# A change to a kernel

A Trainium2 kernel in Tile for eight cores. Each change is traced through the code before it is run; then its result is given, and at the end why.

## The inputs

From the reference program:

~~~python
D_MODEL = 1024
BATCH = 1
SEQ = 1024
DEPTH = 2
N_A_LAYERS = DEPTH // 2
N_B_LAYERS = DEPTH - N_A_LAYERS
CHUNK = 128
GMLP_WIDTH = 2 * D_MODEL
GMLP_GROUPS = 8
N_HEADS = 16
HEAD_DIM = D_MODEL // N_HEADS
D_FF = 4 * D_MODEL
Q_BLOCK = 128
MOD_INIT = 0.5
EPS = 1e-6
kernel_name = "yoco_gmlp_stickbreaking_hybrid"
_drawn_inputs = setup_float32
def setup_float32(seed: int = 0) -> dict:
    key = jax.random.key(0)
    ks = jax.random.split(key, 20)
    D = D_MODEL
    W = GMLP_WIDTH
    def nrm(k, shape, s):
        return jax.random.normal(k, shape, jnp.float32) * s
    return {
        "x": nrm(ks[0], (BATCH, SEQ, D), 1.0),
        "c": nrm(ks[1], (BATCH, D), 1.0),
        "mod_w": nrm(ks[2], (DEPTH, D, 6 * D), MOD_INIT * D ** -0.5),
        "mod_b": nrm(ks[3], (DEPTH, 6 * D), 0.02),
        "norm_g": 1.0 + nrm(ks[4], (DEPTH, 2, D), 0.02),
        "mlp_w_up": nrm(ks[5], (DEPTH, D, D_FF), D ** -0.5),
        "mlp_w_down": nrm(ks[6], (DEPTH, D_FF, D), D_FF ** -0.5),
        "a_w_in": nrm(ks[7], (N_A_LAYERS, D, 2 * W), D ** -0.5),
        "a_v_norm_g": 1.0 + nrm(ks[8], (N_A_LAYERS, W), 0.02),
        "a_w_spatial": nrm(ks[9], (N_A_LAYERS, GMLP_GROUPS, CHUNK, CHUNK), CHUNK ** -0.5),
        "a_b_spatial": 1.0 + nrm(ks[10], (N_A_LAYERS, GMLP_GROUPS, CHUNK), 0.02),
        "a_w_out": nrm(ks[11], (N_A_LAYERS, W, D), W ** -0.5),
        "kv_mod_w": nrm(ks[12], (D, 2 * D), MOD_INIT * D ** -0.5),
        "kv_mod_b": nrm(ks[13], (2 * D,), 0.02),
        "kv_norm_g": 1.0 + nrm(ks[14], (D,), 0.02),
        "kv_w": nrm(ks[15], (D, 2 * D), D ** -0.5),
        "k_norm_g": 1.0 + nrm(ks[16], (HEAD_DIM,), 0.02),
        "b_w_q": nrm(ks[17], (N_B_LAYERS, D, D), D ** -0.5),
        "q_norm_g": 1.0 + nrm(ks[18], (N_B_LAYERS, HEAD_DIM), 0.02),
        "b_w_out": nrm(ks[19], (N_B_LAYERS, D, D), D ** -0.5),
    }
def setup_float32(seed=0):
    import zlib
    import numpy as np
    out = dict(_drawn_inputs(seed))
    spreads = {}
    factors = {'norm_g': 2.775,
     'a_v_norm_g': 8.0,
     'a_b_spatial': 7.583,
     'kv_mod_b': 6.496,
     'kv_norm_g': 8.0,
     'k_norm_g': 8.0,
     'q_norm_g': 8.0}
    for name, (base, spread) in spreads.items():
        noise = np.random.default_rng([zlib.crc32(name.encode()), seed]).standard_normal(out[name].shape)
        drawn = base * np.exp(spread * noise) if base else spread * noise
        out[name] = __import__('jax').numpy.asarray(drawn.astype(out[name].dtype))
    for name, factor in factors.items():
        out[name] = (out[name] * factor).astype(out[name].dtype)
    return out
def setup_inputs():
    return {k: jnp.asarray(v).astype(jnp.bfloat16) for k, v in setup_float32(0).items()}
~~~

## The kernel

This version passes the check below. Parts that the changes do not touch are left out, as marked.

~~~python
from contextlib import ExitStack
import concourse.bass as bass
from concourse import mybir
from concourse.masks import make_identity
ACT = mybir.ActivationFunctionType
ALU = mybir.AluOpType
ENG = mybir.EngineType
BF = mybir.dt.bfloat16
F16 = mybir.dt.float16
F32 = mybir.dt.float32
G = [list(range(8))]
EPS = 1e-6
NEG = -1e30
ALL8 = ("core_a", "core_b", "hbm")
def input_shard_spec():
    return {
        "mlp_w_up": (None, None, ALL8),
        "mlp_w_down": (None, ALL8, None),
        "a_w_spatial": (None, ALL8, None, None),
        "a_b_spatial": (None, ALL8, None),
        "a_v_norm_g": (None, ALL8),
        "a_w_out": (None, ALL8, None),
        "b_w_q": (None, None, ALL8),
        "b_w_out": (None, ALL8, None),
    }
def kernel(tc, ins, outs):
    nc = tc.nc
    out = outs[0]
    pid = nc.sync.partition_id()
    with ExitStack() as es:
        const = es.enter_context(tc.sbuf_pool(name="const", bufs=1))
        wp = es.enter_context(tc.sbuf_pool(name="wp", bufs=1))
        act = es.enter_context(tc.sbuf_pool(name="act", bufs=2))
        mwp_stack = ExitStack()
        mwp = mwp_stack.enter_context(tc.sbuf_pool(name="mwp", bufs=1))
        pp = es.enter_context(tc.psum_pool(name="pp", bufs=4))
        pa = es.enter_context(tc.psum_pool(name="pa", bufs=2))
        def dep(inst, on, sync):
            kind = mybir.DependencyClass.Sync if sync else mybir.DependencyClass.NoSync
            tc.add_manual_dep(inst.ins, on.ins.name,
                              mybir.DependencyInfo(kind, mybir.DependencyReason.DATA), reason="order")
        def rows128(ap):
            return ap.rearrange("(k p) -> k p", p=128)
        def kp(ap):
            return ap.rearrange("(k p) c -> p k c", p=128)
        mw, modb = {}, {}
        def load_mod(i, src, bsrc, n, off, gate=None, pool=mwp, tag=None):
            mw[i] = pool.tile([128, 8, 128 * n], BF, name=f"mw{i}", tag=tag or f"mw{i}")
            modb[i] = const.tile([8, 128], BF, name=f"modb{i}")
            d = nc.sync.dma_start(out=mw[i][:], in_=kp(src)[:, :, bass.ds(pid * (128 * n) + off, 128 * n)])
# ... lines 51 to 87 stand in the diff
        w_out = wp.tile([128, 2, 1024], BF, name="w_out")
        def load_up(l, gate):
            if l == 1:
                up[l] = wp.tile([128, 8, 512], BF, name=f"up{l}")
            dep(nc.sync.dma_start(out=up[l][:], in_=kp(ins["mlp_w_up"][l, :, :])), gate, True)
        def load_dn(l, gate):
            if l == 1:
# ... lines 95 to 108 stand in the diff
        make_identity(nc, ident[:])
        ident16 = const.tile([128, 128], F16, name="ident16")
        onesD = const.tile([128, 128], BF, name="onesD")
        nc.vector.memset(onesD[:], 1.0 / 1024)
        bones = const.tile([128, 128], BF, name="bones")
        nc.vector.memset(bones[:], 0.0)
        for e in range(2):
            nc.vector.memset(bones[64 * e:64 * e + 64, 64 * e:64 * e + 64], 1.0 / 64)
        def mask(name, dt, op, fill, base, cm):
            t = const.tile([128, 128], dt, name=name)
            nc.gpsimd.memset(t[:], 0.0 if fill else 1.0)
            nc.gpsimd.affine_select(out=t[:], in_=t[:], compare_op=op, fill=fill, base=base,
# ... lines 121 to 125 left out
        keep = mask("keep", F16, ALU.is_gt, 0.0, 0, -1)
        nc.gpsimd.tensor_copy(ident16[:], ident[:])
        epsb = const.tile([128, 1], F32, name="epsb")
        nc.vector.memset(epsb[:], EPS)
        def ps_mm(dtype=F32, shape=(128, 512)):
            return pp.tile(list(shape), dtype, name="mm")
        def exchange(dst, src, stream, **word):
            reducing = "reduce" in word
            with tc.collective(replica_groups=G, shared_outs=[dst], shared_ins=[src] if reducing else [],
                               sems=1, stream=stream) as cc:
                inc = cc.remote_dma_broadcast_einops(dst, src, remote_sem=cc.sems[0], **word)
                cc.wait_inc(cc.sems[0], inc, acquire=[dst], acquire_for_writing=[src] if reducing else [])
            return cc.last_trigger
        def allgather(dst, src, stream):
            return exchange(dst, src, stream, repeat="R p f -> S p R f")
        def rscatter(dst, src, stream):
            return exchange(dst, src, stream, reduce="R p (S a) f -> S p (a f)", op=ALU.add, sizes={"S": 8})
        def alltoall(dst, src, stream):
            return exchange(dst, src, stream, rearrange="R p S f -> S p R f")
        def rsqrt(dst, src, scale, w):
            x = act.tile([128, 64], F32, name="rx")[:, 0:w]
            nc.vector.tensor_scalar(x, src, scale, EPS, ALU.mult, ALU.add)
            i = act.tile([128, 64], mybir.dt.int32, name="ri")[:, 0:w]
            nc.vector.tensor_scalar(i, x.bitcast(mybir.dt.int32), 1, None, ALU.arith_shift_right)
            nc.vector.tensor_scalar(i, i, -1.0, 1597463007.0, ALU.mult, ALU.add)
            y = i.bitcast(F32)
            t = act.tile([128, 64], F32, name="rt")[:, 0:w]
            for it in range(3):
                nc.vector.tensor_tensor(t, y, y, ALU.mult)
# ... lines 155 to 173 stand in the diff
            return a[:]
        xT = []
        pending = {0: [], 1: []}
        def absorb(h):
            for kind, t, k0, nk in pending[h]:
                x = xT[h][:, k0:k0 + nk, :].rearrange("p k f -> p (k f)")
                if kind == "fold":
                    nc.vector.tensor_tensor(x, x, t, ALU.add)
                else:
                    ps = ps_mm()
                    for r in range(8):
# ... lines 185 to 205 stand in the diff
                nc.vector.tensor_tensor(own[:], xa[:], s.unsqueeze(2).to_broadcast([128, 8, 64]), ALU.add)
            every = act.tile([128, 8, 512], BF, name="nall")
            trig = allgather(every[:], own[:].rearrange("p k f -> p (k f)"), "AB"[h])
            return every, trig
        cnt = [0]
        def evict_scaled(dst, ps, g, dve_every=2):
            cnt[0] += 1
            if cnt[0] % dve_every:
                nc.scalar.activation(dst, ps, ACT.Copy, scale=g)
            else:
                nc.vector.tensor_scalar(dst, ps, g, None, ALU.mult)
        def rf(t):
            return t.rearrange("p (r f) -> p r f", r=8)
        def project(h, lhs, rhss, gate, pieces=1, a2a=False, hooks={}):
# ... lines 220 to 222 left out
            if a2a:
                recvs = act.tile([128, pieces, 8, 64 * nk], BF, name="recv", tag="hT", bufs=1)
            for k in range(8):
                if k % nk == 0:
                    part = parts[:, k // nk, :, :]
                ps = ps_mm()
# ... lines 229 to 231 left out
                evict_scaled(part[:, :, 64 * kk:64 * kk + 64], rf(ps[:]), gate[:, k:k + 1])
# ... lines 233 to 236 left out
                    else:
                        red = act.tile([128, 64 * nk], BF, name=f"red{nk}")
                        red = red[:]
                        trig = rscatter(red, part, "AB"[h])
                    pending[h].append(("a2a" if a2a else "fold", red, k - kk, nk))
                if k in hooks:
                    hooks[k]()
            return trig
        def mlp(h, l, every, gate, hooks={}, **kw):
            hid = act.tile([128, 4, 512], BF, name="hid")
            for i in range(4):
                ps = ps_mm()
# ... lines 249 to 275 stand in the diff
            vss = mwp.tile([128, 4], F32, name="vss", bufs=2)
            for n2 in range(2):
                ps = ps_mm()
                for n in (2 * n2, 2 * n2 + 1):
                    o = ps[:, 256 * (n % 2):256 * (n % 2) + 256]
                    for k in range(8):
                        nc.tensor.matmul(o, hT[:, k, 128 * n:128 * n + 128], w_in[:, k, 256:512],
                                         start=(k == 0), stop=(k == 7))
                nc.scalar.activation(vg[:, 2 * n2:2 * n2 + 2, :].rearrange("p a b -> p (a b)"), ps[:], ACT.Gelu)
                for n in (2 * n2, 2 * n2 + 1):
                    sq = mwp.tile([128, 256], BF, name="vsq", bufs=2)
                    if n % 2:
                        nc.scalar.activation(sq[:], vg[:, n, :], ACT.Square, accum_out=vss[:, n:n + 1])
                    else:
                        nc.vector.scalar_tensor_tensor(sq[:], vg[:, n, :], 1.0, vg[:, n, :], ALU.mult, ALU.mult,
                                                       accum_out=vss[:, n:n + 1])
            vse = mwp.tile([128, 8, 4], F32, name="vse", bufs=2)
            trig = allgather(vse[:], vss[:], "s")
            gs[h] = dict(vg=vg, vse=vse, hT=hT, u=mwp.tile([128, 2, 512], BF, name="u", bufs=2),
                         uz=mwp.tile([128, 2, 512], BF, name="uz", bufs=2))
            return trig
        def gmlp_u(h, i):
            g = gs[h]
            ps = ps_mm()
            for k in range(8):
# ... lines 301 to 314 stand in the diff
                    nc.tensor.matmul(ps[:, 128 * n:128 * n + 128], g["vg"][:, n, 128 * i:128 * i + 128],
                                     wsn[:, n, :], start=True, stop=True)
                z = mwp.tile([128, 4, 128], F32, name="zg", bufs=2)
                nc.vector.scalar_tensor_tensor(z[:], ps[:].rearrange("p (n t) -> p n t", n=4),
                                               vecs2[:, 8 + i:9 + i],
                                               bsp[:].unsqueeze(1).to_broadcast([128, 4, 128]),
                                               ALU.mult, ALU.add)
                nc.vector.tensor_tensor(g["uz"][:, i, :], z[:].rearrange("p n t -> p (n t)"), g["u"][:, i, :], ALU.mult)
        def gmlp_out(h, **kw):
            uz = gs[h]["uz"]
            return project(h, lambda i, k: w_out[:, i, 128 * k:128 * k + 128], [uz[:, i, :] for i in range(2)],
                           g1_0, **kw)
        qT = const.tile([128, 1024], BF, name="qT")
        kT = const.tile([128, 1024], BF, name="kT")
        vT = const.tile([128, 1032], F32, name="vT")
# ... lines 330 to 372 stand in the diff
            sps = [mwp.tile([128, 8, 512], BF, name=f"sp{e}", tag=("mw1", "sp1")[e]) for e in range(2)]
            for e, j in order:
                c0 = max(0, (j - 4 * h) * 128)
                diag = j >= 4 * h
                z = pa.tile([128, 512], F32, name="az", bufs=3)
                nc.tensor.matmul(z[:, c0:512], kT[64 * e:64 * e + 64, 128 * j:128 * j + 128],
                                 qT[64 * e:64 * e + 64, 512 * h + c0:512 * h + 512],
                                 start=True, stop=not diag)
                if diag:
# ... lines 382 to 389 stand in the diff
            def av(e, j):
                c0, wt = wts.pop((e, j))
                nc.tensor.matmul(po[64 * e:64 * e + 64, c0:512], dv[:, j, 64 * e:64 * e + 64], wt[:, c0:512],
                                 start=(j == nj - 1), stop=(j == 0), skip_group_check=True)
            for n, (e, j) in enumerate(order):
                c0 = max(0, (j - 4 * h) * 128)
                diag = j >= 4 * h
                if j < nj - 1:
                    cp = max(0, (j + 1 - 4 * h) * 128)
                    nc.tensor.matmul(acc[e][:, cp:512], tric[:], sp[e, j + 1][:, cp:512], start=False, stop=False,
                                     skip_group_check=True)
                nc.tensor.matmul(acc[e][:, c0:512], tri[:], sp[e, j][:, c0:512], start=(j == nj - 1), stop=(j == 0),
                                 skip_group_check=True)
                if n >= 2:
                    av(*order[n - 2])
                wt = act.tile([128, 512], F16, name="wt", bufs=4)
                nc.scalar.activation(wt[:, c0:512], acc[e][:, c0:512], ACT.Exp, scale=-1.0)
                if diag:
                    nc.vector.tensor_tensor(wt[:, c0:c0 + 128], wt[:, c0:c0 + 128], keep[:], ALU.mult)
                wts[e, j] = (c0, wt)
            av(*order[-2])
            av(*order[-1])
            oT = act.tile([128, 512], BF, name="oT")
            nc.vector.tensor_tensor(oT[:], po[:], vT[:, 512 * h + 7:512 * h + 519], ALU.add)
            return project(h, lambda i, k: wo[:, k, :], [oT[:]], g1_1)
        def final(h):
            for q in range(2):
                mine = [p for p in pending[h] if p[3] == 4 and p[2] == 4 * q]
                if mine:
                    rest = [p for p in pending[h] if p not in mine]
                    pending[h] = mine
                    absorb(h)
                    pending[h] = rest
                else:
                    absorb(h)
                xb = act.tile([128, 4, 64], BF, name="xb")
                nc.vector.tensor_copy(xb[:], xT[h][:, 4 * q:4 * q + 4, :])
                rows = act.tile([64, 512], BF, name="rows")
                ps = ps_mm(BF, (64, 512))
                for k in range(4):
                    nc.tensor.transpose(ps[:, 128 * k:128 * k + 128], xb[:, k, :], ident[:])
                nc.vector.tensor_copy(rows[:], ps[:])
                fin = act.tile([64, 8, 512], BF, name="fin", tag="nall")
                allgather(fin[:], rows[:], "AB"[h])
# ... lines 434 to 490 stand in the diff
            nc.vector.tensor_copy(wsT[:], wps[:])
            nc.gpsimd.affine_select(out=wsT[:], in_=wsT[:], compare_op=ALU.is_ge, fill=0.0, base=0,
# ... lines 493 to 545 stand in the diff
~~~

## The check

Each version is built for the chip and then run in the instruction-level simulator with its race detector on. The run must end, and the outputs must be finite and agree with the reference within bounds. A version can fail by a data race, a semaphore race, a deadlock, NaN or inf, wrong values, a read of memory that it has not written, or a refusal by the build. The simulator fills memory that was never written with NaN and refuses most reads of bytes that still belong to an earlier tile. Tile gives a tile its slot at its first write; tiles of one tag take their slots in the order in which the code first writes them, while other ready work may be reordered; a deadlock over slots is found when the kernel is built. The race detector takes semaphore waits and drains, with what follows from them, as order. Queue order serves between TensorE's matmuls and transposes, except in the row-tile case below; on another engine it does not order a compute instruction's write after an earlier compute instruction's read, whatever the distance. It also counts as data races, when nothing orders them, two engines on one PSUM bank and 32-partition quadrant, reads included; two matmuls from different row tiles of one tiling mode into one bank and quadrant; and two Pool instructions in which different Q7 cores both read or both write the same 16 partitions, the cores being counted from each operand's start partition. A wait on an engine's compute instruction covers its earlier compute instructions. Most reads of SBUF or PSUM bytes last written under another tensor's name are refused, padding included.

## Change 1, to the kernel above

~~~diff
--- before.py
+++ after.py
@@ -51,37 +51,24 @@
             if gate is not None:
                 dep(d, gate, True)
             nc.sync.dma_start(out=modb[i][0:n, :], in_=rows128(bsrc[bass.ds(pid * (128 * n) + off, 128 * n)]))
-        vec = const.tile([64, 128], BF, name="vec")
-        nc.vector.memset(vec[:], 0.0)
+        cvec = const.tile([8, 128], BF, name="cvec")
+        vec = const.tile([32, 128], BF, name="vec")
+        vec2 = const.tile([32, 128], BF, name="vec2")
         xrow = act.tile([128, 4, 1024], BF, name="xrow", tag="hk", bufs=1)
-        nc.scalar.dma_start(out=vec[0:8, :], in_=rows128(ins["c"][0, :]))
-        load_mod(0, ins["mod_w"][0, :, :], ins["mod_b"][0, :], 2, 0)
-        for n in range(2):
-            nc.scalar.dma_start(out=xrow[:, 2 * n:2 * n + 2, :],
-                                in_=ins["x"][0, 256 * n:256 * n + 256, :].rearrange("(n p) d -> p n d", p=128))
-        nc.scalar.dma_start(out=vec[8:40, :], in_=rows128(ins["norm_g"][:, :, :].flatten()))
         xr = const.tile([128, 1024], BF, name="xr")
-        for h in (1, 0):
-            nc.sync.dma_start(out=xr[64 * h:64 * h + 64, :],
-                              in_=ins["x"][0, bass.ds(pid * 64 + 512 * h, 64), :])
         w_in = wp.tile([128, 8, 512], BF, name="w_in")
         w_in_d = kp(ins["a_w_in"][0, :, :])
-        for s in (1, 0):
-            nc.sync.dma_start(out=w_in[:, :, 256 * s:256 * s + 256],
-                              in_=w_in_d[:, :, bass.ds(pid * 256 + 2048 * s, 256)])
         ws = const.tile([128, 128], BF, name="ws")
-        nc.sync.dma_start(out=ws[:], in_=ins["a_w_spatial"][0, 0, :, :])
         bsp = const.tile([128, 128], BF, name="bsp")
-        nc.sync.dma_start(out=bsp[:], in_=ins["a_b_spatial"][0, 0, :].partition_broadcast(128))
-        vec2 = const.tile([64, 128], BF, name="vec2")
+        def load_x(eng, n):
+            eng.dma_start(out=xrow[:, 2 * n:2 * n + 2, :],
+                          in_=ins["x"][0, 256 * n:256 * n + 256, :].rearrange("(n p) d -> p n d", p=128))
+        nc.scalar.dma_start(out=cvec[:], in_=rows128(ins["c"][0, :]))
+        load_x(nc.scalar, 0)
+        nc.scalar.dma_start(out=vec[:], in_=rows128(ins["norm_g"][:, :, :].flatten()))
         nc.vector.memset(vec2[:], 0.0)
-        nc.sync.dma_start(out=vec2[0:8, :], in_=rows128(ins["kv_norm_g"][:]))
-        nc.sync.dma_start(out=vec2[8:10, :], in_=rows128(ins["a_v_norm_g"][0, :]))
-        for e in range(2):
-            nc.sync.dma_start(out=vec2[10:11, 64 * e:64 * e + 64], in_=ins["k_norm_g"][:].unsqueeze(0))
-            nc.sync.dma_start(out=vec2[11:12, 64 * e:64 * e + 64], in_=ins["q_norm_g"][:, :])
         up, dn = {}, {}
-        wq = wkv = wo = None
+        wqkv = wo = None
         for l in range(1):
             up[l] = wp.tile([128, 8, 512], BF, name=f"up{l}")
             dn[l] = wp.tile([128, 4, 1024], BF, name=f"dn{l}")
@@ -95,14 +82,13 @@
                 dn[l] = wp.tile([128, 4, 1024], BF, name=f"dn{l}")
             dep(nc.sync.dma_start(out=dn[l][:], in_=kp(ins["mlp_w_down"][l, :, :])), gate, True)
         def load_qkv(gate):
-            nonlocal wq, wkv, wo
+            nonlocal wqkv, wo
             w = wp.tile([128, 8, 512], BF, name="wqkvo", tag="w_in")
-            wq, wkv = w[:, :, 384:512], w[:, :, 0:256]
-            wo = w[:, :, 256:384]
-            dep(nc.sync.dma_start(out=wq, in_=kp(ins["b_w_q"][0, :, :])), gate, True)
+            wqkv, wo = w[:, :, 0:384], w[:, :, 384:512]
+            dep(nc.sync.dma_start(out=w[:, :, 256:384], in_=kp(ins["b_w_q"][0, :, :])), gate, True)
             kvd = kp(ins["kv_w"][:, :])
             for s in range(2):
-                nc.sync.dma_start(out=wkv[:, :, 128 * s:128 * s + 128],
+                nc.sync.dma_start(out=w[:, :, 128 * s:128 * s + 128],
                                   in_=kvd[:, :, bass.ds(pid * 128 + 1024 * s, 128)])
             nc.sync.dma_start(out=wo, in_=ins["b_w_out"][0, :, :].rearrange("p (k c) -> p k c", k=8))
         ident = const.tile([128, 128], BF, name="ident")
@@ -155,19 +141,36 @@
                 nc.vector.scalar_tensor_tensor(t, t, -0.5, x, ALU.mult, ALU.mult)
                 y2 = dst if it == 2 else y
                 nc.vector.scalar_tensor_tensor(y2, t, 1.5, y, ALU.add, ALU.mult)
-        def gemv(i, n):
+        def gemv(*groups):
+            tot = sum(n for _, n in groups)
+            i0 = groups[0][0]
             ps = ps_mm(F32, (128, 8))
-            for b in range(n):
-                for k in range(8):
-                    nc.tensor.matmul(ps[:, b:b + 1], mw[i][:, k, 128 * b:128 * b + 128], cT[:, k:k + 1],
-                                     start=(k == 0), stop=False)
-                nc.tensor.matmul(ps[:, b:b + 1], modb[i][0:n, :], ident[0:n, b:b + 1], start=False, stop=True)
-            mine = const.tile([128, n], F32, name=f"mm_{i}")
-            nc.vector.tensor_copy(mine[:], ps[:, 0:n])
-            every = const.tile([128, 8, n], F32, name=f"me_{i}")
+            o = 0
+            for i, n in groups:
+                for b in range(n):
+                    for k in range(8):
+                        nc.tensor.matmul(ps[:, o + b:o + b + 1], mw[i][:, k, 128 * b:128 * b + 128], cT[:, k:k + 1],
+                                         start=(k == 0), stop=False)
+                    nc.tensor.matmul(ps[:, o + b:o + b + 1], modb[i][0:n, :], ident[0:n, b:b + 1],
+                                     start=False, stop=True)
+                o += n
+            mine = const.tile([128, tot], F32, name=f"mm_{i0}")
+            nc.vector.tensor_copy(mine[:], ps[:, 0:tot])
+            every = const.tile([128, 8, tot], F32, name=f"me_{i0}")
             allgather(every[:], mine[:], "s")
-            flat = every[:].rearrange("p r b -> p (r b)")
-            return [flat[:, 8 * v:8 * v + 8] for v in range(n)]
+            def vectors():
+                res, o = [], 0
+                for i, n in groups:
+                    if len(groups) == 1:
+                        flat = every[:].rearrange("p r b -> p (r b)")
+                    else:
+                        t = const.tile([128, 8, n], F32, name=f"mv_{i}")
+                        nc.vector.tensor_copy(t[:], every[:, :, o:o + n])
+                        flat = t[:].rearrange("p r b -> p (r b)")
+                    res += [flat[:, 8 * v:8 * v + 8] for v in range(n)]
+                    o += n
+                return res
+            return vectors
         def scaled(dst_name, sc, g):
             a = const.tile([128, 8], F32, name=dst_name)
             nc.vector.scalar_tensor_tensor(a[:], sc, 1.0, g, ALU.add, ALU.mult)
@@ -185,21 +188,29 @@
                         nc.tensor.matmul(ps[:, 0:64 * nk], ident[:], t[:, r, :], start=(r == 0), stop=(r == 7))
                     nc.vector.tensor_tensor(x, x, ps[:, 0:64 * nk], ALU.add)
             pending[h] = []
-        def norm(h, a=None, s=None):
+        def rsqrt_act(dst, src, scale):
+            nc.scalar.activation(dst, src, ACT.Ln, scale=scale, bias=epsb[:])
+            nc.scalar.activation(dst, dst, ACT.Exp, scale=-0.5)
+        nst = {}
+        def norm_a(h, a=None):
             absorb(h)
             sq = act.tile([128, 8, 64], BF, name="nsq", bufs=1)
             nc.scalar.activation(sq[:], xT[h][:], ACT.Square)
+            xa = None
             if a is not None:
                 xa = act.tile([128, 8, 64], F32, name="nxa", bufs=1)
                 nc.vector.tensor_tensor(xa[:], xT[h][:], a.unsqueeze(2).to_broadcast([128, 8, 64]), ALU.mult)
+            nst[h] = sq, xa
+        def norm_b(h, s=None):
+            sq, xa = nst[h]
             ps = ps_mm(F32, (128, 64))
             for k in range(8):
                 nc.tensor.matmul(ps[:], onesD[:], sq[:, k, :], start=(k == 0), stop=(k == 7))
             rstd = act.tile([128, 64], F32, name="nrstd")
-            rsqrt(rstd[:], ps[:], 1.0, 64)
+            rsqrt_act(rstd[:], ps[:], 1.0)
             rb = rstd[:].unsqueeze(1).to_broadcast([128, 8, 64])
             own = act.tile([128, 8, 64], BF, name="nown")
-            if a is None:
+            if s is None:
                 nc.vector.tensor_tensor(own[:], xT[h][:], rb, ALU.mult)
             else:
                 nc.vector.tensor_tensor(xa[:], xa[:], rb, ALU.mult)
@@ -249,27 +260,13 @@
                 for k in range(8):
                     nc.tensor.matmul(rf(ps[:]), up[l][:, k, 128 * i:128 * i + 128],
                                      every[:, :, 64 * k:64 * k + 64], start=(k == 0), stop=(k == 7))
-                if i % 2:
-                    r = act.tile([128, 512], F32, name="relu")
-                    nc.scalar.activation(r[:], ps[:], ACT.Relu)
-                    nc.scalar.activation(hid[:, i, :], r[:], ACT.Square)
-                else:
-                    r = act.tile([128, 512], F32, name="relu")
-                    nc.scalar.activation(r[:], ps[:], ACT.Relu)
-                    nc.vector.tensor_tensor(hid[:, i, :], r[:], r[:], ALU.mult)
+                r = act.tile([128, 512], F32, name="relu")
+                nc.scalar.activation(r[:], ps[:], ACT.Relu)
+                nc.vector.tensor_tensor(hid[:, i, :], r[:], r[:], ALU.mult)
                 if ("up", i) in hooks:
                     hooks["up", i]()
             return project(h, lambda i, k: dn[l][:, i, 128 * k:128 * k + 128], [hid[:, i, :] for i in range(4)],
                            gate, hooks=hooks, **kw)
-        def modulate(every, a, s, name, on_act=False):
-            hT = act.tile([128, 8, 512], BF, name=name, bufs=1)
-            for k in range(8):
-                src = every[:, :, 64 * k:64 * k + 64]
-                if on_act:
-                    nc.scalar.activation(rf(hT[:, k, :]), src, ACT.Identity, bias=s[:, k:k + 1], scale=a[:, k:k + 1])
-                else:
-                    nc.vector.tensor_scalar(rf(hT[:, k, :]), src, a[:, k:k + 1], s[:, k:k + 1], ALU.mult, ALU.add)
-            return hT
         gs = {}
         def gmlp_v(h, hT):
             vg = mwp.tile([128, 4, 256], BF, name="vg", bufs=2)
@@ -301,14 +298,17 @@
                 nc.tensor.matmul(ps[:], w_in[:, k, 128 * i:128 * i + 128], g["hT"][:, k, :],
                                  start=(k == 0), stop=(k == 7))
             nc.scalar.activation(g["u"][:, i, :], ps[:], ACT.Gelu)
-        def gmlp_z(h):
+        def gmlp_s(h):
             g = gs[h]
             vr = mwp.tile([128, 4], F32, name="vr", bufs=2)
             nc.vector.tensor_reduce(vr[:], g["vse"][:].rearrange("p r n -> p n r"), mybir.AxisListType.X, ALU.add)
             rsqrt(vr[:], vr[:], 1.0 / 2048, 4)
-            wsn = mwp.tile([128, 4, 128], BF, name="wsn", bufs=2)
+            g["wsn"] = wsn = mwp.tile([128, 4, 128], BF, name="wsn", bufs=2)
             for n in range(4):
                 nc.vector.tensor_scalar(wsn[:, n, :], wsT[:], vr[:, n:n + 1], None, ALU.mult)
+        def gmlp_z(h):
+            g = gs[h]
+            wsn = g["wsn"]
             for i in range(2):
                 ps = ps_mm()
                 for n in range(4):
@@ -330,43 +330,64 @@
         dv = const.tile([128, 8, 128], F16, name="dv")
         rk = const.tile([128, 8, 2], F32, name="rk")
         nc.gpsimd.memset(vT[:, 0:8], 0.0)
+        sh1_1 = sc1_1 = g1_1 = sh2_1 = sc2_1 = g2_1 = kv_sh = kv_sc = a1_1 = a2_1 = akv = None
+        bqkv = const.tile([128, 3], F32, name="bqkv")
+        def fold_modulation():
+            hl = const.tile([128, 2, 8, 2], BF, name="hl")
+            for i, s in enumerate((kv_sh, sh1_1)):
+                nc.vector.tensor_copy(hl[:, i, :, 0], s)
+                nc.vector.tensor_tensor(hl[:, i, :, 1], s, hl[:, i, :, 0], ALU.subtract)
+            ps = ps_mm(F32, (128, 3, 2))
+            for i in range(3):
+                for k in range(8):
+                    nc.tensor.matmul(ps[:, i, :], wqkv[:, k, 128 * i:128 * i + 128], hl[:, i // 2, k, :],
+                                     start=(k == 0), stop=(k == 7))
+            nc.vector.tensor_reduce(bqkv[:], ps[:], mybir.AxisListType.X, ALU.add)
+            for k in range(8):
+                nc.vector.tensor_scalar(wqkv[:, k, 0:256], wqkv[:, k, 0:256], akv[:, k:k + 1], None, ALU.mult)
+                nc.vector.tensor_scalar(wqkv[:, k, 256:384], wqkv[:, k, 256:384], a1_1[:, k:k + 1], None, ALU.mult)
         def qkv(h, e):
-            hk = modulate(e, akv, kv_sh, "hk")
-            hq = modulate(e, a1_1, sh1_1, "hT", on_act=True)
-            ps = ps_mm()
-            for k in range(8):
-                nc.tensor.matmul(ps[:], wkv[:, k, 0:128], hk[:, k, :], start=(k == 0), stop=(k == 7))
+            def proj(i):
+                ps = ps_mm()
+                for k in range(8):
+                    nc.tensor.matmul(rf(ps[:]), wqkv[:, k, 128 * i:128 * i + 128], e[:, :, 64 * k:64 * k + 64],
+                                     start=(k == 0), stop=(k == 7))
+                return ps
+            ps = proj(0)
             sqk = act.tile([128, 512], BF, name="qsq")
-            nc.scalar.activation(sqk[:], ps[:], ACT.Square)
-            nc.vector.tensor_copy(kT[:, 512 * h:512 * h + 512], ps[:])
-            pq = ps_mm()
-            for k in range(8):
-                nc.tensor.matmul(pq[:], wq[:, k, :], hq[:, k, :], start=(k == 0), stop=(k == 7))
+            nc.scalar.activation(sqk[:], ps[:], ACT.Square, bias=bqkv[:, 0:1])
+            nc.vector.tensor_scalar(kT[:, 512 * h:512 * h + 512], ps[:], bqkv[:, 0:1], gqk[:], ALU.add, ALU.mult)
+            pq = proj(2)
             sq = act.tile([128, 512], BF, name="qsq")
-            nc.scalar.activation(sq[:], pq[:], ACT.Square)
+            nc.scalar.activation(sq[:], pq[:], ACT.Square, bias=bqkv[:, 2:3])
             ks = ps_mm(F32, (128, 8))
             for n in range(4):
                 nc.tensor.matmul(ks[:, 2 * n:2 * n + 2], sqk[:, 128 * n:128 * n + 128], bones[:, 0:128:64],
                                  start=True, stop=True)
-            rsqrt(rk[:, 4 * h:4 * h + 4, :].rearrange("p a b -> p (a b)"), ks[:], 1.0, 8)
+            rsqrt_act(rk[:, 4 * h:4 * h + 4, :].rearrange("p a b -> p (a b)"), ks[:], 1.0)
+            pv = ps_mm()
+            for k in range(4):
+                nc.tensor.matmul(rf(pv[:]), wqkv[:, k, 128:256], e[:, :, 64 * k:64 * k + 64],
+                                 start=(k == 0), stop=False)
             ss = ps_mm()
             nc.tensor.matmul(ss[:], bones[:], sq[:], start=True, stop=True)
             rs = act.tile([128, 512], F32, name="qrs", bufs=1)
-            nc.scalar.activation(rs[:], ss[:], ACT.Ln, bias=epsb[:])
-            nc.scalar.activation(rs[:], rs[:], ACT.Exp, scale=-0.5)
-            nc.vector.scalar_tensor_tensor(qT[:, 512 * h:512 * h + 512], pq[:], gqk[:], rs[:], ALU.mult, ALU.mult)
-            ps = ps_mm()
-            for k in range(8):
-                nc.tensor.matmul(ps[:], wkv[:, k, 128:256], hk[:, k, :], start=(k == 0), stop=(k == 7))
+            rsqrt_act(rs[:], ss[:], 1.0)
+            for k in range(4, 8):
+                nc.tensor.matmul(rf(pv[:]), wqkv[:, k, 128:256], e[:, :, 64 * k:64 * k + 64],
+                                 start=False, stop=(k == 7))
+            nc.vector.scalar_tensor_tensor(qT[:, 512 * h:512 * h + 512], pq[:], bqkv[:, 2:3], rs[:], ALU.add, ALU.mult)
             o = 8 + 512 * h
-            nc.vector.tensor_copy(vT[:, o:o + 512], ps[:])
+            nc.vector.tensor_scalar(vT[:, o:o + 512], pv[:], bqkv[:, 1:2], None, ALU.add)
             d = act.tile([128, 512], F16, name="dvT", bufs=1)
             nc.vector.tensor_tensor(d[:], vT[:, o - 1:o + 511], vT[:, o:o + 512], ALU.subtract)
-            pt = ps_mm(F16, (128, 4, 128))
-            for n in range(4):
-                nc.tensor.transpose(pt[:, n, :], d[:, 128 * n:128 * n + 128], ident16[:])
-            nc.vector.tensor_copy(dv[:, 4 * h:4 * h + 4, :], pt[:])
-        def attention(h, mid=None):
+            def transpose_dv():
+                pt = ps_mm(F16, (128, 4, 128))
+                for n in range(4):
+                    nc.tensor.transpose(pt[:, n, :], d[:, 128 * n:128 * n + 128], ident16[:])
+                nc.vector.tensor_copy(dv[:, 4 * h:4 * h + 4, :], pt[:])
+            return transpose_dv
+        def attention(h, early, mid):
             nj = 4 * h + 4
             order = [(e, j) for j in range(nj - 1, -1, -1) for e in range(2)]
             sp = {}
@@ -382,8 +403,8 @@
                     nc.tensor.matmul(z[:, c0:c0 + 128], ident[:], negm[:], start=False, stop=True)
                 sp[e, j] = sps[e][:, j, :]
                 nc.scalar.activation(sp[e, j][:, c0:512], z[:, c0:512], ACT.Softplus, scale=rk[:, j, e:e + 1])
-            if mid:
-                mid()
+            early()
+            mid()
             po = pa.tile([128, 512], F32, name="ao", bufs=1)
             acc = [pa.tile([128, 512], F32, name="az", bufs=3) for e in range(2)]
             wts = {}
@@ -434,57 +455,70 @@
                 nc.sync.dma_start(
                     out=out[0, 512 * h:512 * h + 512, 512 * q:512 * q + 512].rearrange("(r f) d -> f r d", f=64),
                     in_=fin[:])
-        with tc.manual_schedule(engines={ENG.PE, ENG.Activation, ENG.DVE}):
-            vps = ps_mm(BF, (128, 64))
-            nc.tensor.transpose(vps[:], vec[:], ident[0:64, 0:64])
+        with tc.manual_schedule(engines={ENG.PE, ENG.Activation, ENG.DVE, ENG.SP}):
+            nc.scalar.preload_act_table_set("natural_log_exp_and_others")
+            load_mod(0, ins["mod_w"][0, :, :], ins["mod_b"][0, :], 2, 0)
+            load_x(nc.sync, 1)
+            nc.sync.dma_start(out=w_in[:, :, 256:512], in_=w_in_d[:, :, bass.ds(pid * 256 + 2048, 256)])
+            for h in (1, 0):
+                nc.sync.dma_start(out=xr[64 * h:64 * h + 64, :],
+                                  in_=ins["x"][0, bass.ds(pid * 64 + 512 * h, 64), :])
+            nc.sync.dma_start(out=w_in[:, :, 0:256], in_=w_in_d[:, :, bass.ds(pid * 256, 256)])
+            nc.sync.dma_start(out=ws[:], in_=ins["a_w_spatial"][0, 0, :, :])
+            nc.sync.dma_start(out=bsp[:], in_=ins["a_b_spatial"][0, 0, :].partition_broadcast(128))
+            nc.sync.dma_start(out=vec2[8:10, :], in_=rows128(ins["a_v_norm_g"][0, :]))
+            cps = ps_mm(BF, (128, 64))
+            nc.tensor.transpose(cps[:, 0:8], cvec[:], ident[0:8, 0:8])
             cT = const.tile([128, 8], BF, name="cT")
-            nc.vector.tensor_copy(cT[:], vps[:, 0:8])
-            vecs = const.tile([128, 64], F32, name="vecs")
+            nc.vector.tensor_copy(cT[:], cps[:, 0:8])
+            mod0 = gemv((0, 2))
+            vps = ps_mm(BF, (128, 32))
+            nc.tensor.transpose(vps[:], vec[:], ident[0:32, 0:32])
+            vecs = const.tile([128, 32], F32, name="vecs")
             nc.vector.tensor_copy(vecs[:], vps[:])
-            sh1_0, sc1_0 = gemv(0, 2)
             def ng(l, i):
-                o = 8 + (2 * l + i) * 8
+                o = (2 * l + i) * 8
                 return vecs[:, o:o + 8]
             xss = const.tile([128, 4], F32, name="xss")
-            for n in range(4):
-                sq = mwp.tile([128, 1024], BF, name="xsq", tag="zg", bufs=2)
-                if n % 2 == 0:
-                    nc.scalar.activation(sq[:], xrow[:, n, :], ACT.Square, accum_out=xss[:, n:n + 1])
+            xrs = const.tile([128, 4], F32, name="xrs")
+            xps = [ps_mm(BF, (128, 2, 512)) for _ in range(4)]
+            for m in range(2):
+                for n in (2 * m, 2 * m + 1):
+                    sq = mwp.tile([128, 1024], BF, name="xsq", tag="zg", bufs=2)
+                    if n % 2 == 0:
+                        nc.scalar.activation(sq[:], xrow[:, n, :], ACT.Square, accum_out=xss[:, n:n + 1])
+                    else:
+                        nc.vector.scalar_tensor_tensor(sq[:], xrow[:, n, :], 1.0, xrow[:, n, :], ALU.mult, ALU.mult,
+                                                       accum_out=xss[:, n:n + 1])
+                rsqrt_act(xrs[:, 2 * m:2 * m + 2], xss[:, 2 * m:2 * m + 2], 1.0 / 1024)
+                for n in (2 * m, 2 * m + 1):
+                    nc.vector.tensor_scalar(xrow[:, n, :], xrow[:, n, :], xrs[:, n:n + 1], None, ALU.mult)
+                    for k in range(8):
+                        nc.tensor.transpose(xps[k // 2][:, k % 2, 128 * n:128 * n + 128],
+                                            xrow[:, n, 128 * k:128 * k + 128], ident[:])
+            sh1_0, sc1_0 = mod0()
+            a1_0 = scaled("a1_0", sc1_0, ng(0, 0))
+            hT0 = act.tile([128, 8, 512], BF, name="hT", bufs=1)
+            for k in range(8):
+                src = xps[k // 2][:, k % 2, :]
+                if k % 5 not in (1, 3):
+                    nc.vector.tensor_scalar(hT0[:, k, :], src, a1_0[:, k:k + 1], sh1_0[:, k:k + 1], ALU.mult, ALU.add)
                 else:
-                    nc.vector.scalar_tensor_tensor(sq[:], xrow[:, n, :], 1.0, xrow[:, n, :], ALU.mult, ALU.mult,
-                                                   accum_out=xss[:, n:n + 1])
-            xps = ps_mm(BF, (128, 8, 128))
-            for k in range(8):
-                nc.tensor.transpose(xps[:, k, :], xr[:, 128 * k:128 * k + 128], ident[:])
-            xrs = const.tile([128, 4], F32, name="xrs")
-            rsqrt(xrs[:], xss[:], 1.0 / 1024, 4)
-            for n in range(4):
-                nc.vector.tensor_scalar(xrow[:, n, :], xrow[:, n, :], xrs[:, n:n + 1], None, ALU.mult)
+                    nc.scalar.activation(hT0[:, k, :], src, ACT.Identity, bias=sh1_0[:, k:k + 1],
+                                         scale=a1_0[:, k:k + 1])
             for h in range(2):
                 t = const.tile([128, 8, 64], F32, name=f"xT{h}")
                 xT.append(t)
-            nc.scalar.copy(xT[1][:], xps[:, :, 64:128])
-            x1, x1_trig = norm(1)
-            nc.scalar.copy(xT[0][:], xps[:, :, 0:64])
-            dep(nc.sync.dma_start(out=w_out[:], in_=kp(ins["a_w_out"][0, :, :])), x1_trig, True)
-            load_mod(1, ins["mod_w"][0, :, :], ins["mod_b"][0, :], 4, 2048)
-            a1_0 = scaled("a1_0", sc1_0, ng(0, 0))
-            hT0 = act.tile([128, 8, 512], BF, name="hT", bufs=1)
-            for k in range(8):
-                ps = ps_mm(BF)
-                for n in range(4):
-                    nc.tensor.transpose(ps[:, 128 * n:128 * n + 128], xrow[:, n, 128 * k:128 * k + 128], ident[:])
-                if k % 2:
-                    nc.vector.tensor_scalar(hT0[:, k, :], ps[:], a1_0[:, k:k + 1], sh1_0[:, k:k + 1], ALU.mult, ALU.add)
-                else:
-                    nc.scalar.activation(hT0[:, k, :], ps[:], ACT.Identity, bias=sh1_0[:, k:k + 1],
-                                         scale=a1_0[:, k:k + 1])
-            vps = ps_mm(BF, (128, 64))
-            nc.tensor.transpose(vps[:], vec2[:], ident[0:64, 0:64])
-            vecs2 = const.tile([128, 64], F32, name="vecs2")
-            nc.vector.tensor_copy(vecs2[:], vps[:])
-            gqk = const.tile([128, 1], F32, name="gqk")
-            nc.vector.scalar_tensor_tensor(gqk[:], vecs2[:, 10:11], 0.125, vecs2[:, 11:12], ALU.mult, ALU.mult)
+            rps = ps_mm(BF, (128, 8, 128))
+            for k in range(8):
+                nc.tensor.transpose(rps[:, k, :], xr[:, 128 * k:128 * k + 128], ident[:])
+            nc.scalar.copy(xT[1][:], rps[:, :, 64:128])
+            norm_a(1, a1_0)
+            x1, x1_trig = norm_b(1, sh1_0)
+            nc.vector.tensor_copy(xT[0][:], rps[:, :, 0:64])
+            load_mod(1, ins["mod_w"][0, :, :], ins["mod_b"][0, :], 4, 2048, gate=x1_trig)
+            nc.sync.dma_start(out=w_out[:], in_=kp(ins["a_w_out"][0, :, :]))
+            vps2 = ps_mm(BF, (128, 32))
             wps = ps_mm(BF, (128, 128))
             nc.tensor.transpose(wps[:], ws[:], ident[:])
             wsT = const.tile([128, 128], BF, name="wsT")
@@ -493,53 +527,68 @@
                                     pattern=[[1, 128]], channel_multiplier=-1)
             vt0 = gmlp_v(0, hT0)
             load_up(0, vt0)
+            nc.sync.dma_start(out=vec2[0:8, :], in_=rows128(ins["kv_norm_g"][:]))
+            for e in range(2):
+                nc.sync.dma_start(out=vec2[10:11, 64 * e:64 * e + 64], in_=ins["k_norm_g"][:].unsqueeze(0))
+                nc.sync.dma_start(out=vec2[11:12, 64 * e:64 * e + 64], in_=ins["q_norm_g"][:, :])
             gmlp_u(0, 0)
             gmlp_u(0, 1)
-            hT1 = modulate(x1, a1_0, sh1_0, "hk")
+            gmlp_s(0)
+            mod1 = gemv((1, 4))
+            hT1 = act.tile([128, 8, 512], BF, name="hk", bufs=1)
+            for k in range(8):
+                nc.vector.tensor_copy(rf(hT1[:, k, :]), x1[:, :, 64 * k:64 * k + 64])
             vt1 = gmlp_v(1, hT1)
             load_mod(2, ins["mod_w"][1, :, :], ins["mod_b"][1, :], 3, 0, gate=vt1, pool=wp, tag="up1")
             load_mod(4, ins["mod_w"][1, :, :], ins["mod_b"][1, :], 3, 3072, pool=wp, tag="dn1")
+            nc.tensor.transpose(vps2[:], vec2[:], ident[0:32, 0:32])
+            vecs2 = const.tile([128, 32], F32, name="vecs2")
+            nc.vector.tensor_copy(vecs2[:], vps2[:])
+            gqk = const.tile([128, 1], F32, name="gqk")
+            nc.vector.scalar_tensor_tensor(gqk[:], vecs2[:, 10:11], 0.125, vecs2[:, 11:12], ALU.mult, ALU.mult)
             gmlp_z(0)
-            g1_0, sh2_0, sc2_0, g2_0 = gemv(1, 4)
+            g1_0, sh2_0, sc2_0, g2_0 = mod1()
             a2_0 = scaled("a2_0", sc2_0, ng(0, 1))
             gmlp_u(1, 0)
-            p0 = gmlp_out(0)
+            p0 = gmlp_out(0, hooks={4: lambda: gmlp_s(1)})
             load_dn(0, p0)
+            gmlp_z(1)
             gmlp_u(1, 1)
-            gmlp_z(1)
-            p1 = gmlp_out(1)
-            m0, t = norm(0, a2_0, sh2_0)
-            load_mod(3, ins["kv_mod_w"][:, :], ins["kv_mod_b"][:], 2, 0, gate=t, tag="mw0")
             hold = {}
+            def m0():
+                hold["m0"], t = norm_b(0, sh2_0)
+                load_mod(3, ins["kv_mod_w"][:, :], ins["kv_mod_b"][:], 2, 0, gate=t, tag="mw0")
+            gmlp_out(1, hooks={3: lambda: norm_a(0, a2_0), 5: m0})
             def n1():
-                hold["m1"], t = norm(1, a2_0, sh2_0)
+                hold["m1"], t = norm_b(1, sh2_0)
                 load_qkv(t)
-            p0 = mlp(0, 0, m0, g2_0, hooks={("up", 3): n1})
+            p0 = mlp(0, 0, hold["m0"], g2_0, hooks={("up", 1): lambda: norm_a(1, a2_0), ("up", 2): n1})
+            mod2 = gemv((2, 3), (4, 3), (3, 2))
             load_up(1, p0)
+            def q0():
+                hold["q0"], t = norm_b(0)
             def vectors1():
-                hold["mod"] = gemv(2, 3) + gemv(4, 3)
-                hold["kv"] = gemv(3, 2)
-            def q0():
-                hold["q0"], t = norm(0)
-            p1 = mlp(1, 0, hold["m1"], g2_0, hooks={("up", 3): q0, ("up", 2): vectors1})
+                nonlocal sh1_1, sc1_1, g1_1, sh2_1, sc2_1, g2_1, kv_sh, kv_sc, a1_1, a2_1, akv
+                sh1_1, sc1_1, g1_1, sh2_1, sc2_1, g2_1, kv_sh, kv_sc = mod2()
+                a1_1 = scaled("a1_1", sc1_1, ng(1, 0))
+                a2_1 = scaled("a2_1", sc2_1, ng(1, 1))
+                akv = scaled("akv", kv_sc, vecs2[:, 0:8])
+                fold_modulation()
+            p1 = mlp(1, 0, hold["m1"], g2_0, hooks={("up", 2): lambda: norm_a(0), ("up", 3): q0, 2: vectors1})
             load_dn(1, p1)
-            sh1_1, sc1_1, g1_1, sh2_1, sc2_1, g2_1 = hold["mod"]
-            kv_sh, kv_sc = hold["kv"]
-            a1_1 = scaled("a1_1", sc1_1, ng(1, 0))
-            a2_1 = scaled("a2_1", sc2_1, ng(1, 1))
-            akv = scaled("akv", kv_sc, vecs2[:, 0:8])
-            nc.scalar.preload_act_table_set("natural_log_exp_and_others")
-            qkv(0, hold["q0"])
+            tv = qkv(0, hold["q0"])
             def q1():
-                hold["q1"], t = norm(1)
-            attention(0, q1)
-            qkv(1, hold["q1"])
+                norm_a(1)
+                hold["q1"], t = norm_b(1)
+            attention(0, tv, q1)
+            tv = qkv(1, hold["q1"])
             def m0n():
-                hold["m0"], t = norm(0, a2_1, sh2_1)
-            attention(1, m0n)
+                norm_a(0, a2_1)
+                hold["m0"], t = norm_b(0, sh2_1)
+            attention(1, tv, m0n)
             def m1n():
-                hold["m1"], t = norm(1, a2_1, sh2_1)
-            mlp(0, 1, hold["m0"], g2_1, hooks={("up", 3): m1n})
+                hold["m1"], t = norm_b(1, sh2_1)
+            mlp(0, 1, hold["m0"], g2_1, hooks={("up", 2): lambda: norm_a(1, a2_1), ("up", 3): m1n})
             mlp(1, 1, hold["m1"], g2_1, hooks={("up", 3): lambda: final(0)}, pieces=2, a2a=True)
             final(1)
         mwp_stack.close()
~~~

### Trace

1. Hunks in order.
- Head: `vec` splits into `cvec` [8,128] and `vec` [32,128]; `vec2` becomes [32,128]; loads of `xrow`, `xr`, `w_in`, `ws`, `bsp` move.
- `load_qkv`: one tile `wqkvo`, with k at 0:128, v at 128:256, q at 256:384 and `wo` at 384:512.
- `gemv` takes several groups, returns the closure `vectors`, and adds tiles `mv_*`.
- `norm` splits into `norm_a`/`norm_b` with `nst`; `rsqrt_act` uses Ln and Exp on ScalarE.
- `mlp` relu squares all on VectorE; `modulate` goes.
- `gmlp_z` splits into `gmlp_s` (`vr`, `wsn`) and `gmlp_z`.
- `qkv` folds the modulation into weights and `bqkv`; `transpose_dv` is deferred into `attention` as `early`.
- Main block: SP joins the manual schedule; `xps` is four "mm" tiles; the order of the gemv, gmlp and norm calls changes.

2. Head: are all rows of the vector tiles written before the transposes? `norm_g` is 2·2·1024 = 4096 elements = 32 rows of 128, so `vec` is filled without a memset. `cvec` takes 1024/128 = 8 rows. `vec2` keeps `nc.vector.memset(vec2[:], 0.0)`, then DMAs fill rows 8:10, 0:8, 10 and 11; all of them come before `nc.tensor.transpose(vps2[:], vec2[:], ident[0:32, 0:32])`. `ng` drops its offset of 8, matching c leaving `vec`. Only `cps[:, 0:8]` is written and read. Closed.

3. `vps2 = ps_mm(BF, (128, 32))` is called long before its transpose. Can it hold a slot too early? A slot is given at first write, so it takes its place among the "mm" tiles after `gmlp_v(1, hT1)`. Closed.

4. `xps`: four tiles, each 2·512 bf16 = 2048 bytes = one bank, filling all four "mm" slots. Is anything else needed meanwhile? The earlier tiles `cps`, the gemv `ps` and `vps` are released by the DVE copies to `cT`, `mine` and `vecs`, none of which waits for `xps`. Until the `hT0` reads, only `scaled` and `mod0()` run, without PSUM. `rps` follows in code and its slot comes from `xps[0]` after k = 0, 1. No cycle. k = 0 on DVE and k = 1 on ACT read the same bank; Tile serialises same-bank accesses by two engines within one tensor. Closed.

5. `gemv` with several groups: `(2,3),(4,3),(3,2)` gives tot = 8 and `ps` is (128, 8). For i = 2, o = 0..2; i = 4, 3..5; i = 3, 6..7. Each column's group ends before the next `start=True`, which clears only bits. `t[:, r, b]` flattened gives index r·n + b, matching source columns `pid*(128*n)`. Result order is `sh1_1, sc1_1, g1_1, sh2_1, sc2_1, g2_1, kv_sh, kv_sc`. Correct. `mw[2]` is read by these matmuls before `load_up(1, p0)` reuses tag "up1", and `mw[4]` before `load_dn(1, p1)`.

6. `norm_a`/`norm_b`: `nsq` and `nxa` have one buffer. The pairs run (1), (0), (1), (0), (1), (0), (1), each `norm_b` before the next `norm_a`. `norm_b(0)` without s meets `norm_a(0)` without a. Hook 5 sets `hold["m0"]` during `gmlp_out(1, ...)`, before `mlp(0, 0, hold["m0"], ...)` evaluates it. Closed.

7. `fold_modulation`: `hl` carries s as a bf16 head plus remainder, `i // 2` picks kv, kv, q, and the reduce over the last axis gives s·W per column. The matmuls read the unscaled weights; the in-place `tensor_scalar` comes later on DVE, and Tile tracks that WAR. `kT` takes (k + b)·gqk while `qT` takes (q + b)·rs, so the product is the same as before. `vT` gets `bqkv[:, 1:2]`. Both pointer scalars of `kT` are F32. Closed.

8. `qkv` slots: `ps`, `pq`, `ks` and `pv` fill four; `ss` needs the slot of `ps`, released by `sqk` (ACT) and `kT` (DVE), which are ahead of anything waiting on `ss`. `pv` and `ss` are separate tiles, so separate banks. `transpose_dv` runs in `early()`, before the `av` calls read `dv`. Closed.

9. `gmlp_s` and `gmlp_z`: who writes `wsn`? `gmlp_s(0)` is called before `gmlp_z(0)`; `gmlp_s(1)` runs as hook 4 of `gmlp_out(0)`, before `gmlp_z(1)`. `wsn` has two buffers, one per half. Closed for `wsn`.

10. `gmlp_z` also reads `g["u"]`. Its loop is `for i in range(2)` and ends with `nc.vector.tensor_tensor(g["uz"][:, i, :], z[:].rearrange(...), g["u"][:, i, :], ALU.mult)`. For h = 0: `gmlp_u(0, 0)` and `gmlp_u(0, 1)` both precede `gmlp_z(0)`. For h = 1 the new order is `gmlp_u(1, 0)`, `gmlp_out(0, ...)`, `load_dn(0, p0)`, `gmlp_z(1)`, `gmlp_u(1, 1)`. Does anything else write `u[:, 1, :]` of half 1?

11. The tile comes from `u=mwp.tile([128, 2, 512], BF, name="u", bufs=2)` in `gmlp_v`, with no memset. Its only printed writer is `nc.scalar.activation(g["u"][:, i, :], ps[:], ACT.Gelu)` in `gmlp_u`. Trip i = 0 of `gmlp_z(1)` reads columns 0..511, written by `gmlp_u(1, 0)`. Trip i = 1 reads columns 512..1023, whose writer is issued one call later.

12. Could the scheduler move the writer forward? Dependencies follow program order: the read comes first, so Tile sees a WAR edge from the `gmlp_z(1)` multiply to the later Gelu, and the order of PE, ACT and DVE is manual here. The read is therefore before the write on every schedule. In the removed lines `gmlp_z(1)` stood after `gmlp_u(1, 1)`.

13. What do the bytes hold? Tag "u" has two buffers; half 0 takes the first and half 1 the second, so the second half of that slot has had no earlier tile of its tag. It is never-written memory, filled with NaN. `uz[:, 1, :]` then feeds `gmlp_out(1, ...)` and would spread NaN into `pending[1]`.

14. Remaining places. SP order: each gated DMA waits on gates or slots released by work earlier in code (`x1_trig`, `vt0`, `vt1`, `p0`, `p1` and the `t` of `norm_b`), so no cycle appears. The "nall" tiles alternate: `x1`, `m0`, `m1`, `q0`, `q1`, then the second `m0` and `m1` and the `fin` tiles, and each predecessor's readers come earlier in the code. The removed late `preload_act_table_set` changes where tables are loaded; the Trainium skill's page on ScalarE's LUTs says that a back-end pass puts a load before every activation that needs one.

15. Weighing: the only fault found is certain on every schedule: `gmlp_z(1)` reads `g["u"][:, 1, :]` before `gmlp_u(1, 1)` writes it. The NaN that would follow is a consequence of that read, so the forecast is a read of never-written memory, with NaN on the way as the alternative name.

Verdict before the run: it reads memory that it has not written, or goes out of bounds (chance of passing: 3 in 100).

### Result

The version read memory that it had not written, or went out of bounds.

~~~text
concourse.bass_interp.WorkerFailure: Worker process crashed during simulation: 1 (exit code 1), 2 (exit code 1), 3 (exit code 1), 4 (exit code 1), 5 (exit code 1), 7 (exit code 1), 8 (exit code 1)
Worker 1 raised RuntimeError: Attempt to read data for sbuf tensor u_534 (id: 80) accessed memory that's uninitialized
(The other workers' errors are in this exception's `raised`, and on stderr.)
~~~

## Trying a fix

Steps 10 to 13 found this fault. The message's tensor `u_534` is the `u` tile of `gmlp_v`: trip i = 1 of `gmlp_z(1)` reads `g["u"][:, 1, :]`, which `gmlp_u(1, 1)` writes only one call later. The repair has to put that writer before the read.

~~~diff
--- before.py
+++ after.py
@@ -553,6 +553,6 @@
             p0 = gmlp_out(0, hooks={4: lambda: gmlp_s(1)})
             load_dn(0, p0)
+            gmlp_u(1, 1)
             gmlp_z(1)
-            gmlp_u(1, 1)
             hold = {}
             def m0():
~~~

With `gmlp_u(1, 1)` first, both halves of `u` are written before `gmlp_z(1)` multiplies by them, as in the version before the change. The swap adds no tile and no space; one "mm" tile changes its place, and its Gelu waits on nothing later. What remains is that the crash may have hidden a second fault in the large change, such as a bank race or values out of bounds, though the build had already succeeded. Chance of passing: 82 in 100.

The patched version passed the check.

The run confirms that writing both halves of `u` before `gmlp_z(1)` suffices in the simulator; the patched version was not run on a chip. The patch cures the fault. It gives up one piece of the new order: trip i = 0 of `gmlp_z(1)`, which was safe, no longer stands ahead of `gmlp_u(1, 1)`. Placing that call right after `gmlp_u(1, 0)` would also put it before the read, but this was not tested.

## Why change 1 failed

The deciding rule comes from the check: a tile's bytes must be written before they are read. Tile takes its dependencies from program order, so it cannot put a later writer before an earlier read. Before the change the two calls stood in the safe order, which protected the loop.

A chip would be harmed as well (not run): it would multiply by whatever SBUF holds there, and `gmlp_out(1, ...)` would carry the wrong `uz` into the result.

The trace in hindsight. The forecast was right. Steps 10 to 12 decided it, and they hold. Step 13's slot argument matches the uninitialized read, and the simulator stopped at that read rather than reporting NaN in an output.

Recounted: 32 rows for `vec`, 8 for `cvec`, tot = 8, 2048 bytes per `xps` tile, and columns 512 to 1023 all stand. Step 6's list of seven pairs stands too: the calls give 1, 0, 1, 0, 1, 0, 1.

Step 14 on table loads rests on the skill's statement about the compiler back end. The patched version keeps the rest of the change and passed, which supports the closings in simulation only.

To carry over. When a reordering moves a helper that loops over both halves of a tile ahead of one of the calls that fill those halves, check each trip's read against its writer in program order, as with `gmlp_z(1)` and `gmlp_u(1, 1)`.
